# A change to a kernel

A Trainium2 kernel in raw Bass for eight cores. Each change is traced through the code before it is run; then its result is given, and at the end why.

## The inputs

From the reference program:

~~~python
D_MODEL = 2048
BATCH = 4
SEQ = 4096
DEPTH = 1
HEAD_DIM = 128
D_ATTN = D_MODEL // 2
N_ATTN_HEADS = D_ATTN // HEAD_DIM
D_GMLP = D_MODEL - D_ATTN
N_GMLP_HEADS = D_GMLP // HEAD_DIM
D_MIX = D_ATTN + D_GMLP
CHUNK = 128
Q_BLOCK = 128
D_FF = 4 * D_MODEL
EPS = 1e-6
def setup_inputs(seed: int = 0) -> dict:
    key = jax.random.key(seed)
    ks = jax.random.split(key, 20)
    L = DEPTH
    nrm = jax.random.normal
    x = nrm(ks[0], (BATCH, SEQ, D_MODEL), jnp.float32)
    norm_mix_g = 1.0 + 0.02 * nrm(ks[1], (L, D_MODEL), jnp.float32)
    w_qkv = nrm(ks[2], (L, D_MODEL, 3 * D_ATTN), jnp.float32) * D_MODEL ** -0.5
    w_f = nrm(ks[3], (L, D_MODEL, N_ATTN_HEADS), jnp.float32) * 0.1 * D_MODEL ** -0.5
    w_g = nrm(ks[4], (L, D_MODEL, 2 * D_GMLP), jnp.float32) * D_MODEL ** -0.5
    w_in = jnp.concatenate([w_qkv, w_f, w_g], axis=-1)
    b_f = jax.random.uniform(ks[5], (L, N_ATTN_HEADS), jnp.float32, 1.0, 5.0)
    gmlp_ln_g = 1.0 + 0.02 * nrm(ks[6], (L, D_GMLP), jnp.float32)
    gmlp_ln_b = 0.02 * nrm(ks[7], (L, D_GMLP), jnp.float32)
    w_s = nrm(ks[8], (L, N_GMLP_HEADS, CHUNK, CHUNK), jnp.float32) * CHUNK ** -0.5
    b_s = 1.0 + 0.1 * nrm(ks[9], (L, N_GMLP_HEADS, CHUNK), jnp.float32)
    attn_out_g = 1.0 + 0.02 * nrm(ks[10], (L, D_ATTN), jnp.float32)
    gmlp_out_g = 1.0 + 0.02 * nrm(ks[11], (L, D_GMLP), jnp.float32)
    w_out = nrm(ks[12], (L, D_MIX, D_MODEL), jnp.float32) * D_MIX ** -0.5
    norm_ffn_g = 1.0 + 0.02 * nrm(ks[13], (L, D_MODEL), jnp.float32)
    w_ff1 = nrm(ks[14], (L, D_MODEL, D_FF), jnp.float32) * D_MODEL ** -0.5
    w_ff2 = nrm(ks[15], (L, D_FF, D_MODEL), jnp.float32) * D_FF ** -0.5
    norm_final_g = 1.0 + 0.02 * nrm(ks[16], (D_MODEL,), jnp.float32)
    return {"x": x, "norm_mix_g": norm_mix_g, "w_in": w_in, "b_f": b_f,
            "gmlp_ln_g": gmlp_ln_g, "gmlp_ln_b": gmlp_ln_b, "w_s": w_s, "b_s": b_s,
            "attn_out_g": attn_out_g, "gmlp_out_g": gmlp_out_g, "w_out": w_out,
            "norm_ffn_g": norm_ffn_g, "w_ff1": w_ff1, "w_ff2": w_ff2,
            "norm_final_g": norm_final_g}
~~~

## The kernel

This version passes the check below. Parts that the changes do not touch are left out, as marked.

~~~python
import contextlib
import itertools
import numpy as np
import concourse.bass as bass
import concourse.mybir as mybir
from concourse.bass_utils import run_bass_kernel_spmd
F32 = mybir.dt.float32
BF16 = mybir.dt.bfloat16
U8 = mybir.dt.uint8
I32 = mybir.dt.int32
AF = mybir.ActivationFunctionType
ALU = mybir.AluOpType
BIG = 30000.0
EPS = 1e-6
GELU = AF.Gelu_apprx_tanh
DM = 2048
NH = 8
DFF = 8192
NCH = 4
KC = DM // 128
DA = NH * 128
EC = 2 * NH
NOWN = NCH * 512
NTOT = 2 * NOWN
DIN = 5 * DA + NH
NT = 2 * NCH
NBLK = NTOT // 128
NDG = DM // 512
NFG = DFF // 2048
NPG = NH // 4
NQC = NOWN // 512
SCALE = 1.0 / float(np.sqrt(128.0))
ORDER = list(range(NCH, NT)) + list(range(NCH))
class Arena:
    def __init__(self, nc, nbytes):
        self.nc = nc
        slab = nc.alloc_sbuf_tensor("arena", [128, nbytes], U8)
        self.base = nc.lookup_mloc(slab).addr
        self.size = nbytes
        self.off = 0
        self.n = 0
    def alloc(self, name, shape, dtype):
        nb = (4 if dtype == F32 else 2) * int(np.prod(shape[1:]))
        off = (self.off + 31) // 32 * 32
        assert off + nb <= self.size, "SBUF arena overflow at %s: %d + %d > %d" % (name, off, nb, self.size)
        self.n += 1
        t = self.nc.alloc_sbuf_tensor_at("%s_%d" % (name, self.n), list(shape), dtype, offset=self.base + off)
        self.off = off + nb
        return t
class Chain:
    def __init__(self, e, sem):
        self.e, self.sem, self.n = e, sem, 0
    def did(self, ins):
        ins.then_inc(self.sem, 1)
        self.n += 1
    def settle(self):
        self.e.wait_ge(self.sem, self.n)
def build():
    nc = bass.Bass("TRN2", target_bir_lowering=False)
    def din(name, shape):
        return nc.dram_tensor(name, list(shape), F32, kind="ExternalInput").ap()
# ... lines 62 to 67 left out
    w_ff2 = din("w_ff2", [DFF, DM])
    g1col_d = din("g1col", [128, KC])
    g2col_d = din("g2col", [128, KC])
    gfin_d = din("gfin", [1, DM])
    gacol_d = din("gacol", [128, NH])
# ... lines 73 to 78 left out
    out_d = nc.dram_tensor("out", [NOWN, DM], F32, kind="ExternalOutput").ap()
    def dscr(name, shape):
        return nc.dram_tensor(name, list(shape), BF16, kind="Internal").ap()
# ... lines 82 to 84 left out
    F_d = nc.dram_tensor("F_d", [NH, NOWN], F32, kind="Internal").ap()
# ... lines 86 to 93 left out
    def mk_piece(name, src):
        pieces[name] = (dscr("wb_" + name, [128, 16, 512]), src.rearrange("(c p) n -> p c n", p=128))
    out_names = ["out%d" % d for d in range(NDG)]
    for dg in range(NDG):
        mk_piece(out_names[dg], w_out[:, dg * 512:(dg + 1) * 512])
    for fg in range(NFG):
        for fq in range(4):
            c0 = fg * 2048 + fq * 512
# ... lines 102 to 104 left out
    cast_order = out_names + ["ff1_0_%d" % i for i in range(4)]
    for fg in range(NFG):
        if fg + 1 < NFG:
            cast_order += ["ff1_%d_%d" % (fg + 1, i) for i in range(4)]
        cast_order += ["ff2_%d_%d" % (fg, i) for i in range(4)]
# ... lines 110 to 113 left out
    def then_piece(name, by, upto, slot=None):
        if slot is None:
            slot = n_ring[0] % 3
            n_ring[0] += 1
        n_slot[slot] += 1
        ring_order.append((name, slot, n_slot[slot], by, upto))
    def pieces_in_turn(names, by):
        for name in names:
            done[by] += 4
            then_piece(name, by, done[by])
    def pieces_at_once(names, by, at, slot):
        for i, name in enumerate(names):
            then_piece(name, by, done[by] + 13 + i, slot if i == at else None)
        done[by] += 16
    pieces_at_once(out_names, "op", 3, 3)
    for tt in range(NCH):
        pieces_in_turn(["ff1_0_%d" % fq for fq in range(4)], "f1")
        for fg in range(NFG):
            if fg + 1 < NFG:
                pieces_in_turn(["ff1_%d_%d" % (fg + 1, fq) for fq in range(4)], "f1")
            if fg == NFG - 1 and tt + 1 < NCH:
                pieces_in_turn(out_names, "op")
            if fg == NFG - 1 and tt == NCH - 1:
                pieces_at_once(["ff2_%d_%d" % (fg, dg) for dg in range(NDG)], "f2", 2, 4)
            else:
                pieces_in_turn(["ff2_%d_%d" % (fg, dg) for dg in range(NDG)], "f2")
    def out_stage(tt, b):
        return (ost_last if tt == NCH - 1 else ost)[b % 2]
    def by_block(at_once):
        return [(dg, b) for b in range(4) for dg in range(NDG)] if at_once else [(dg, b) for dg in range(NDG) for b in range(4)]
    op_order = [by_block(tt == 0) for tt in range(NCH)]
    f2_order = [[by_block(tt == NCH - 1 and fg == NFG - 1) for fg in range(NFG)] for tt in range(NCH)]
    A = Arena(nc, 207 * 1024)
    ident_f = A.alloc("ident_f", [128, 128], F32)
# ... lines 148 to 152 left out
    par = A.alloc("par", [128, 4], F32)
    g1col = A.alloc("g1col", [128, KC], F32)
    g2col = A.alloc("g2col", [128, KC], F32)
    gacol = A.alloc("gacol", [128, NH], F32)
    ggcol = A.alloc("ggcol", [128, NH], F32)
    bfb = A.alloc("bfb", [128, NH], F32)
    LF = A.alloc("LF", [128, NBLK, NH], F32)
    NEGF = A.alloc("NEGF", [128, NBLK, NH], F32)
    NEGFM = A.alloc("NEGFM", [128, NBLK // 2, NH], F32)
    SSQ = A.alloc("SSQ", [128, 2, NOWN // 128], F32)
    RR = A.alloc("RR", [128, 2, NOWN // 128], F32)
# ... lines 164 to 167 left out
    W = [A.alloc("W%d" % i, [128, KC, 512], BF16) for i in range(4)]
    kst = [A.alloc("kst%d" % i, [128, 4, 512], BF16) for i in range(2)]
    Wf = A.alloc("Wf", [128, KC, NH], BF16)
    hT = [A.alloc("hT%d" % i, [128, KC, 512], BF16) for i in range(4)]
    vst_off = A.off
    vst = A.alloc("vst", [128, NH, 4, 128], BF16)
# ... lines 174 to 201 left out
    TOT = A.alloc("TOT", [128, 2 * NCH, 4, NH], F32)
    Wc = A.alloc("Wc", [128, 2 * NCH, 4, NH], F32)
    CT = A.alloc("CT", [128, 2 * NCH, NH], F32)
    PT = A.alloc("PT", [128, NCH, NH], F32)
    RUN = A.alloc("RUN", [128, NCH, NH], F32)
    BASE = A.alloc("BASE", [128, 2 * NCH, NH], F32)
    OFF = A.alloc("OFF", [128, 2 * NCH, 4, NH], F32)
    FTM = A.alloc("FTM", [128, NBLK // 2, NH], F32)
    FH = A.alloc("FH", [128, 3, NH, NBLK // 2], BF16)
    NTB, NP = 3, 6
# ... lines 212 to 218 left out
    SQ = A.alloc("SQ", [128, 512], F32)
# ... lines 220 to 233 left out
    h_off = A.off
    h2T = A.alloc("h2T", [128, KC, 512], BF16)
    A.off = h_off
    mT = A.alloc("mT", [128, EC, 512], BF16)
# ... lines 238 to 244 left out
    A.off = at_off
    xnb2 = [A.alloc("xnb2_%d" % i, [128, DM], BF16) for i in range(4)]
    A.off = at_off
    ost_last = [A.alloc("ost_last%d" % i, [128, DM], F32) for i in range(2)]
# ... lines 249 to 259 left out
    ps = [nc.alloc_psum_tensor("ps%d" % i, [128, 512], F32) for i in range(8)]
    def psb(i):
        return ps[i][:].bitcast(BF16)
    PS_T, PS_R, PS_F, PS_SQ = (0, 1), (2, 3, 4, 5), 6, 0
# ... lines 264 to 267 left out
    def then_use(kind, t, pi, b):
        by = "D" if kind in "kq" else "A"
        n_by[by] += 1
        use_no[kind, t, pi, b] = len(use_by)
        use_by.append(by)
        use_cnt.append(n_by[by])
# ... lines 274 to 291 left out
    def use_done(kind, t, pi, b):
        return use_no[kind, t, pi, b] + 1
# ... lines 294 to 297 left out
    PS_S, PS_O, PS_L = (2, 3), (4, 5), (6, 7)
    PS_S0 = (0, 1, 2, 3)
    LOOK = 3
# ... lines 301 to 303 left out
    for qi in range(NCH):
        first = len(items)
        for h in range(NH):
            kbs = []
            for j in range(qi):
                kbs += [(0, j * 4 + b, False, None) for b in range(4)]
                kbs += [(1, j * 4 + b, False, None) for b in range(4)]
            kbs += [(1, qi * 4 + b, True, None) for b in range(4)]
            kbs += [(0, qi * 4 + b, False, b) for b in range(4)]
            for n, (ext, s, masked, dg) in enumerate(kbs):
# ... lines 314 to 316 left out
    NI, NU = len(items), NH * NCH
    N0 = tile_items[0][1]
    masks_to = []
    for it in items:
        masks_to.append((masks_to[-1] if masks_to else 0) + (it[6] is not None))
    def geom(it):
        c0 = 0 if it[6] is None else it[6] * 128
        return c0, 512 - c0
    def item_at(qi, k):
        first, n = tile_items[qi]
        return first + k if 0 <= k < n else None
    def unit_ending(qi, k):
        g = item_at(qi, k)
        return items[g][0] if g is not None and unit_last[items[g][0]] == g else None
    def sums_lag(qi):
        return LOOK + (1 if qi == 0 else 2)
    def n_steps(qi):
        return tile_items[qi][1] + sums_lag(qi) + 2
# ... lines 335 to 350 left out
    M_ALL = 2 * (NFG - 1) * 16 + 16
    def m_range(tt):
        return (4 if tt == 0 else 9), M_ALL - 11
    def steps_at(tt, m, j):
        if tt + 1 >= NCH:
            return range(0)
        m0, m1 = m_range(tt)
        if m < m0 or m >= m1:
            return range(0)
        p, n = 3 * (m - m0) + j, 3 * (m1 - m0)
        return range(n_steps(tt + 1) * p // n, n_steps(tt + 1) * (p + 1) // n)
    units_through = {}
    for tt in range(NCH - 1):
        for m in range(M_ALL):
            units_through[tt, m] = [u for j in range(3) for k in steps_at(tt, m, j)
                                    for u in [unit_ending(tt + 1, k - LOOK)] if u is not None]
    with contextlib.ExitStack() as es:
        def sem(name):
            return es.enter_context(nc.semaphore(name))
        s_cast = {name: sem("cast_" + name) for name in cast_order}
        s_const, s_gconst = sem("consts"), sem("gmlp_consts")
        s_w = {name: sem("w_" + name) for name in list(w_slot) + ["f"]}
        s_ring = [sem("ring%d" % i) for i in range(5)]
        s_x = [sem("xin%d" % i) for i in range(2)]
        s_kst = [sem("kst%d" % i) for i in range(2)]
        s_Fd = sem("F_stored")
        s_vst, s_mst = sem("vst"), sem("mst")
        s_uk, s_uv, s_uq, s_uf = [[sem("unit_%s%d" % (k, i)) for i in range(2)] for k in ("k", "v", "q", "f")]
        s_ast = [sem("ast_out%d" % i) for i in range(2)]
        s_gfin, s_mT = sem("gfin"), sem("mT")
        s_x1 = [sem("x1_%d" % i) for i in range(2)]
        s_out = [sem("out%d" % i) for i in range(2)]
        s_pool0, s_cst = sem("pool_consts"), sem("dve_consts")
        s_mm, s_f, s_tr = sem("group_done"), sem("f_done"), sem("transposed")
        s_mix, s_ssq = sem("mixed"), sem("ssq_done")
        s_evD, s_evA, s_fe, s_hT = sem("emptied_dve"), sem("emptied_act"), sem("f_emptied"), sem("hT_ready")
        s_sq, s_xn, s_dv = sem("x_squared"), sem("x_normed"), sem("dve_chain")
        s_vln, s_t1, s_gm, s_sqb, s_mw, s_ssqe = sem("vln"), sem("t1"), sem("gm"), sem("gm_squared"), sem("mst_written"), sem("ssq_emptied")
        s_lfe, s_lfl, s_cum, s_FH = sem("gate_exp"), sem("gate_log"), sem("gate_cum"), sem("FH_ready")
        s_ft, s_fsb = sem("F_transposed"), sem("F_copied")
        s_S, s_T, s_P, s_M, s_PV = sem("S"), sem("T"), sem("P"), sem("P_masked"), sem("PV")
        s_acc, s_sums, s_lnl = sem("P_added"), sem("sums"), sem("ln_sums")
        s_lc, s_an, s_pl, s_SQ, s_astw, s_ssqa = sem("Lc"), sem("an"), sem("pool_chain"), sem("SQ"), sem("ast"), sem("ssqa")
        s_RR = sem("RR")
        s_op, s_ope = sem("outproj"), sem("outproj_added")
        s_f1, s_relu, s_aT = sem("ff1"), sem("relu"), sem("aT")
        s_f2, s_f2e = sem("ff2"), sem("ff2_added")
        s_h2s, s_h2n, s_tr2, s_h2T = sem("x1_squared"), sem("x1_normed"), sem("x1_transposed"), sem("h2T")
        s_fs, s_fo = sem("final_squared"), sem("final_out")
        block = es.enter_context(nc.Block())
        s_done = {"op": s_op, "f1": s_f1, "f2": s_f2}
        N_SSQ = NCH * 4
        def projections_over(e):
            e.wait_ge(s_mm, len(use_by))
            e.wait_ge(s_ssq, N_SSQ)
            e.wait_ge(s_sqb, 2 * N_SSQ)
            e.wait_ge(s_evA, n_by["A"])
            e.wait_ge(s_evD, n_by["D"])
            e.wait_ge(s_mw, 2 * N_SSQ)
            e.wait_ge(s_ssqe, 1)
            for i in range(2):
                e.wait_ge(s_kst[i], 16 * (NT + NCH))
            e.wait_ge(s_vst, 16 * NT)
            e.wait_ge(s_mst, 16 * NCH)
        @block.sync
        def _(e):
            for dst, src in ((par[:, 0:1], par_d[:]), (g1col[:], g1col_d[:]), (g2col[:], g2col_d[:]), (gacol[:], gacol_d[:]),
                             (ggcol[:], ggcol_d[:]), (bfb[:], bf_d[0:1, :].partition_broadcast(128)), (wsTf[:], wsT_d[:])):
                e.dma_start(out=dst, in_=src).then_inc(s_const, 16)
            for n in range(4 * NT):
                tt, b = ORDER[n // 4], n % 4
                src, r0 = (x_own, tt * 512) if tt < NCH else (x_ext, (tt - NCH) * 512)
                if n >= 2:
                    e.wait_ge(s_xn, n - 1)
                e.dma_start(out=xin[n % 2][:], in_=src[r0 + b * 128:r0 + (b + 1) * 128, :]).then_inc(s_x[n % 2], 16)
            e.wait_ge(s_xn, 4 * NT)
            e.wait_ge(s_tr, 8 * NT)
            for dst, src in ((lng_b[:], lng_d[0:1, :].partition_broadcast(128)), (lnb_b[:], lnb_d[0:1, :].partition_broadcast(128)),
                             (bsb[:].rearrange("p h t -> p (h t)"), bs_d[0:1, :].partition_broadcast(128))):
                e.dma_start(out=dst, in_=src).then_inc(s_gconst, 16)
            ring, last = [0], {}
            def fill_ring(upto):
                while ring[0] < min(upto, len(ring_order)):
                    name, slot, n, by, until = ring_order[ring[0]]
                    e.wait_ge(s_cast[name], 16)
                    if slot in last:
                        e.wait_ge(s_done[last[slot][0]], last[slot][1])
                    elif slot == 4:
                        e.wait_ge(s_fo, 4 * (NCH - 1))
                    e.dma_start(out=wring[slot][:], in_=pieces[name][0][:]).then_inc(s_ring[slot], 16)
                    last[slot] = (by, until)
                    ring[0] += 1
            e.wait_ge(s_fsb, 1)
            e.dma_start(out=F_d.rearrange("h (b t) -> (h b) t", t=128), in_=Fsb[:]).then_inc(s_Fd, 16)
            def load_unit(u):
                qi, h, i = u // NH, u % NH, u % 2
                over = 0 if qi == 2 else 1
                if u >= 2:
                    e.wait_ge(s_PV, unit_last[u - 2] + 1)
                if qi >= 2 and h < 2:
                    e.wait_ge(s_fo, 4 * (qi - 1))
                n = (qi + 1) * 512
                e.dma_start(out=KTu[over][i][:, :, 0:n], in_=KTs[h, :, :].rearrange("p (x t) -> p x t", x=2)[:, :, 0:n]).then_inc(s_uk[i], 16)
                e.dma_start(out=Qu[i][:], in_=QTs[h, :, qi * 512:(qi + 1) * 512]).then_inc(s_uq[i], 16)
                e.dma_start(out=Fqb[i][:], in_=F_d[h:h + 1, qi * 512:(qi + 1) * 512].partition_broadcast(128)).then_inc(s_uf[i], 16)
                e.dma_start(out=Vu[over][i][:, :, 0:4 * (qi + 1), :], in_=Vs[h].rearrange("p (x s) d -> p x s d", x=2)[:, :, 0:4 * (qi + 1), :]).then_inc(s_uv[i], 16)
            def load_merged(tt):
                if tt >= 1:
                    e.wait_ge(s_f1, 64 * tt)
                for i in range(2):
                    e.wait_ge(s_ast[i], 16 * (NH // 2) * (tt + 1))
                e.dma_start(out=mT[:], in_=MTs[:, :, tt * 512:(tt + 1) * 512].rearrange("c p t -> p c t")).then_inc(s_mT, 16)
            def load_x1(tt):
                if tt >= 1:
                    e.wait_ge(s_PV, unit_last[NH * (tt + 1) - 1] + 1)
                e.dma_start(out=x1b[tt % 2][:], in_=x_own[tt * 512:(tt + 1) * 512, :].rearrange("(b p) d -> p b d", p=128)).then_inc(s_x1[tt % 2], 16)
            def load_gfin(tt):
                n = tile_items[tt + 1][0] + tile_items[tt + 1][1]
                e.wait_ge(s_PV, n)
                e.wait_ge(s_P, n)
                e.wait_ge(s_acc, n - N0)
                e.dma_start(out=gfin_b[:], in_=gfin_d[0:1, :].partition_broadcast(128)).then_inc(s_gfin, 16)
            e.wait_ge(s_mm, use_done("u", NCH - 1, NPG - 1, 3))
            for i in range(2):
                e.wait_ge(s_kst[i], 16 * (NT + NCH))
            e.wait_ge(s_vst, 16 * NT)
            e.wait_ge(s_Fd, 16)
            load_unit(0)
            load_unit(1)
            projections_over(e)
            load_unit(2)
            load_unit(3)
            load_x1(0)
            for u in range(4, NH):
                load_unit(u)
                fill_ring(u - 3)
            load_unit(NH)
            load_unit(NH + 1)
            load_merged(0)
            pos = 4
            for tt in range(NCH):
                nxt = tt + 1 < NCH
                m0, m1 = m_range(tt)
                fill_ring(pos + 2)
                for m in range(M_ALL):
                    if nxt and tt >= 1 and m == m0 - 4:
                        load_unit(NH * (tt + 1))
                        load_unit(NH * (tt + 1) + 1)
                    if m % 4 == 3:
                        fill_ring(pos + m // 4 + 3)
                    for u in units_through[tt, m] if nxt else ():
                        if (u + 2) // NH == tt + 1:
                            load_unit(u + 2)
                    if nxt and m == m1 + 1:
                        load_x1(tt + 1)
                        load_gfin(tt)
                    if nxt and m == m1 + 4:
                        load_merged(tt + 1)
                pos += M_ALL // 4
                if nxt:
                    fill_ring(pos + 4)
                    pos += 4
                pos += 4
            fill_ring(len(ring_order))
            for i in range(2):
                e.wait_ge(s_out[i], 16 * (2 * NCH))
        @block.tensor
        def _(e):
            ring = [0]
            def piece():
                name, slot, n, by, until = ring_order[ring[0]]
                ring[0] += 1
                e.wait_ge(s_ring[slot], 16 * n)
                return wring[slot]
            def bank_free(n):
                if n >= 4:
                    e.wait_ge(s_evD if use_by[n - 4] == "D" else s_evA, use_cnt[n - 4])
            def x_transpose(oi, b, half):
                n = 8 * oi + 2 * b + half
                e.wait_ge(s_xn, 4 * oi + b + 1)
                if n >= 2:
                    e.wait_ge(s_hT, n - 1)
                for c in range(8):
                    k = half * 8 + c
                    ins = e.transpose(out=psb(PS_T[half])[:, c * 128:(c + 1) * 128], in_=xnb[b][:, k * 128:(k + 1) * 128], identity=ident_b[:])
                ins.then_inc(s_tr, 1)
            def by_feature(kind, t, pi, j, hTt):
                n = use_no[kind, t, pi, j]
                name = "%s%d" % (kind, pi)
                e.wait_ge(s_w[name], 16)
                bank_free(n)
                for c in range(KC):
                    ins = e.matmul(ps[PS_R[n % 4]][:], lhsT=W[w_slot[name]][:, c, j * 128:(j + 1) * 128], rhs=hTt[:, c, :], start=(c == 0), stop=(c == KC - 1))
                ins.then_inc(s_mm, 1)
            def by_token(kind, t, pi, b, hTt):
                n = use_no[kind, t, pi, b]
                name = "%s%d" % (kind, pi)
                e.wait_ge(s_w[name], 16)
                bank_free(n)
                for c in range(KC):
                    ins = e.matmul(ps[PS_R[n % 4]][:], lhsT=hTt[:, c, b * 128:(b + 1) * 128], rhs=W[w_slot[name]][:, c, :], start=(c == 0), stop=(c == KC - 1))
                ins.then_inc(s_mm, 1)
            def mix(g):
                e.wait_ge(s_vln, g + 1)
                for hh in range(2):
                    bank = 7 if hh == 0 else PS_F
                    if g >= 1:
                        e.wait_ge(s_t1, 2 * (g - 1) + hh + 1)
                    for j in range(4):
                        h = hh * 4 + j
                        ins = e.matmul(ps[bank][:, j * 128:(j + 1) * 128], lhsT=vln[g % 2][:, h * 128:(h + 1) * 128], rhs=wsT[:, h, :], start=True, stop=True)
                    ins.then_inc(s_mix, 1)
            def gm_squares(g):
                e.wait_ge(s_sqb, 2 * g + 2)
                for h in range(NH):
                    ins = e.matmul(ps[PS_SQ][:, g:g + 1], lhsT=sqb[:, g % 2, h, :], rhs=ones_b[:, 0:1], start=(h == 0), stop=(h == NH - 1))
                ins.then_inc(s_ssq, 1)
# ... lines 568 to 570 left out
            for oi in range(NT):
# ... lines 572 to 583 left out
                for b in range(4):
                    for c in range(KC):
                        ins = e.matmul(ps[PS_F][:, b * NH:(b + 1) * NH], lhsT=hTt[:, c, b * 128:(b + 1) * 128], rhs=Wf[:, c, :],
                                       start=(c == 0), stop=(c == KC - 1))
                ins.then_inc(s_f, 1)
            for i, (pi, t, j) in enumerate(itertools.product(range(NPG), range(NCH), range(4))):
                by_feature("q", t, pi, j, hT[t])
                if i == 7:
                    e.wait_ge(s_lfl, 1)
                    e.wait_ge(s_hT, 8 * NT)
                    e.matmul(ps[0][:, 0:NBLK * NH], lhsT=tri_f[:], rhs=LF[:].rearrange("p s h -> p (s h)"), start=True, stop=True).then_inc(s_cum, 1)
                    e.matmul(ps[1][:, 0:NBLK * NH], lhsT=ones_f[:], rhs=LF[:].rearrange("p s h -> p (s h)"), start=True, stop=True).then_inc(s_cum, 1)
                if i == 23:
                    e.wait_ge(s_FH, 1)
# ... lines 598 to 617 left out
            def S(g):
                u, n, nkb, ext, s, masked, dg = items[g]
                i, over = u % 2, (0 if u // NH == 2 else 1)
                c0, N = geom(items[g])
                if n == 0:
                    e.wait_ge(s_uk[i], 16 * (u // 2 + 1))
                    e.wait_ge(s_uq[i], 16 * (u // 2 + 1))
                logits_bank_free(s_no["S", g])
                e.matmul(ps[s_bank[s_no["S", g]]][:, 0:N], lhsT=KTu[over][i][:, ext, s * 128:(s + 1) * 128], rhs=Qu[i][:, c0:c0 + N],
                         start=True, stop=True).then_inc(s_S, 1)
            def logits_bank_free(n):
                uses = [k for k in range(n) if s_bank[k] == s_bank[n]]
                if uses:
                    kind, count = s_by[uses[-1]]
                    e.wait_ge(s_T if kind == "S" else s_lnl, count)
            def unit_sums(u):
                e.wait_ge(s_acc, unit_last[u] + 1 - N0)
                logits_bank_free(s_no["L", u])
                e.matmul(ps[s_bank[s_no["L", u]]][:], lhsT=ones_f[:], rhs=acc[u % 2][:], start=True, stop=True).then_inc(s_sums, 1)
            def PV(g):
                u, n, nkb, ext, s, masked, dg = items[g]
# ... lines 639 to 654 left out
                ins.then_inc(s_PV, 1)
            def attn_step(qi, k):
                g = item_at(qi, k)
                if g is not None:
                    S(g)
                u = unit_ending(qi, k - sums_lag(qi))
                if u is not None and qi >= 1:
                    unit_sums(u)
                g = item_at(qi, k - LOOK)
                if g is not None:
                    PV(g)
            def attn_squares(qi):
                e.wait_ge(s_SQ, qi + 1)
                for b in range(4):
                    ins = e.matmul(ps[PS_S[0]][:, b:b + 1], lhsT=SQ[:, b * 128:(b + 1) * 128], rhs=ones_f[:, 0:1], start=True, stop=True)
                ins.then_inc(s_ssqa, 1)
            e.wait_ge(s_evA, n_by["A"])
            e.wait_ge(s_t1, 2 * N_SSQ)
            e.wait_ge(s_ssqe, 1)
            for k in range(n_steps(0)):
                attn_step(0, k)
            attn_squares(0)
            def outproj(tt):
                e.wait_ge(s_mT, 16 * (tt + 1))
                e.wait_ge(s_RR, tt + 1)
                if tt >= 1:
                    e.wait_ge(s_relu, 64 * tt)
                slot = {}
                for i, (dg, b) in enumerate(op_order[tt]):
                    n = 16 * tt + i
                    pa, pg = 2 * (n % 2), 2 * (n % 2) + 1
                    if dg not in slot:
                        slot[dg] = piece()
                    if n >= 2:
                        e.wait_ge(s_ope, n - 1)
                    for c in range(NH):
                        e.matmul(ps[pa][:], lhsT=mT[:, c, b * 128:(b + 1) * 128], rhs=slot[dg][:, c, 0:512], start=(c == 0), stop=(c == NH - 1))
                    for c in range(NH):
                        ins = e.matmul(ps[pg][:], lhsT=mT[:, NH + c, b * 128:(b + 1) * 128], rhs=slot[dg][:, NH + c, 0:512], start=(c == 0), stop=(c == NH - 1))
                    ins.then_inc(s_op, 1)
                    if tt == 0 and dg == NDG - 1 and b >= 1:
                        x1_transpose(0, b - 1, 0)
                        x1_transpose(0, b - 1, 1)
            def x1_transpose(tt, b, half):
                n = 8 * tt + 2 * b + half
                e.wait_ge(s_h2n, 4 * tt + b + 1)
                if n >= 2:
                    e.wait_ge(s_h2T, n - 1)
                for c in range(8):
                    k = half * 8 + c
                    ins = e.transpose(out=psb(4 + half)[:, c * 128:(c + 1) * 128], in_=xnb2[b][:, k * 128:(k + 1) * 128], identity=ident_b[:])
                ins.then_inc(s_tr2, 1)
            def beside(tt, m, c):
                if c in (5, 10, 15):
                    for k in steps_at(tt, m, c // 5 - 1):
                        attn_step(tt + 1, k)
                if c == 15 and tt + 1 < NCH and m == M_ALL - 4:
                    attn_squares(tt + 1)
            def ff1(tt, fg, m0):
                if fg == 0:
                    e.wait_ge(s_h2T, 8 * (tt + 1))
                    e.wait_ge(s_ope, 16 * (tt + 1))
                for fq in range(4):
                    slot = piece()
                    for j in range(4):
                        n = (tt * NFG + fg) * 16 + fq * 4 + j
                        if n >= 2:
                            e.wait_ge(s_relu, n - 1)
                        for c in range(KC):
                            ins = e.matmul(ps[n % 2][:], lhsT=slot[:, c, j * 128:(j + 1) * 128], rhs=h2T[:, c, :], start=(c == 0), stop=(c == KC - 1))
                            if c == KC - 1:
                                ins.then_inc(s_f1, 1)
                            beside(tt, m0 + fq * 4 + j, c)
            def ff2(tt, fg, m0):
                e.wait_ge(s_aT, (tt * NFG + fg + 1) * 16)
                slot = {}
                for i, (dg, b) in enumerate(f2_order[tt][fg]):
                    n = (tt * NFG + fg) * 16 + i
                    if dg not in slot:
                        slot[dg] = piece()
                    if n >= 2:
                        e.wait_ge(s_f2e, n - 1)
                    for c in range(16):
                        ins = e.matmul(ps[6 + n % 2][:], lhsT=aT[fg % 2][:, c, b * 128:(b + 1) * 128], rhs=slot[dg][:, c, 0:512], start=(c == 0), stop=(c == 15))
                        if c == 15:
                            ins.then_inc(s_f2, 1)
                        beside(tt, m0 + i, c)
                    if fg == NFG - 1 and tt + 1 < NCH and 4 <= i < 12:
                        x1_transpose(tt + 1, (i - 4) // 2, (i - 4) % 2)
            outproj(0)
            x1_transpose(0, 3, 0)
            x1_transpose(0, 3, 1)
            for tt in range(NCH):
                ff1(tt, 0, 0)
                for fg in range(NFG):
                    if fg + 1 < NFG:
                        ff1(tt, fg + 1, 16 + 32 * fg)
                    if fg == NFG - 1 and tt + 1 < NCH:
                        outproj(tt + 1)
                    ff2(tt, fg, 32 + 32 * fg)
        @block.scalar
        def _(e):
            def x_square(oi, b):
                n = 4 * oi + b
                e.wait_ge(s_x[n % 2], 16 * (n // 2 + 1))
                if n >= 1:
                    e.wait_ge(s_sq, n)
                e.activation(out=junk[:], in_=xin[n % 2][:], func=AF.Square, accum_out=st4[:, b:b + 1]).then_inc(s_sq, 1)
            n_kst = [0]
            def store_kst(dst, tile, pi):
                n = n_kst[0]
                n_kst[0] += 1
                e.wait_ge(s_evD, 4 * (n + 1))
                e.dma_start(out=dst[pi * 4:(pi + 1) * 4, :, tile * 512:(tile + 1) * 512].rearrange("h p t -> p h t"), in_=kst[n % 2][:]).then_inc(s_kst[n % 2], 16)
            def from_bank(kind, t, pi, b, out, func):
                n = use_no[kind, t, pi, b]
                e.wait_ge(s_mm, n + 1)
                bank = ps[PS_R[n % 4]][:]
                e.activation(out=out, in_=bank.rearrange("p (h d) -> p h d", d=128) if kind == "v" else bank, func=func).then_inc(s_evA, 1)
            def gm_square(g):
                if g >= 2:
                    e.wait_ge(s_ssq, g - 1)
                for hh in range(2):
                    e.wait_ge(s_gm, 2 * g + hh + 1)
                    e.activation(out=sqb[:, g % 2, hh * 4:(hh + 1) * 4, :], in_=t1[hh][:], func=AF.Square).then_inc(s_sqb, 1)
            for b in range(4):
                x_square(0, b)
            for oi, tt in enumerate(ORDER):
                nxt = oi + 1 < NT
                for pi in range(NPG):
                    if nxt:
                        x_square(oi + 1, 2 * pi)
                        x_square(oi + 1, 2 * pi + 1)
# ... lines 788 to 802 left out
            def u_gelu(t, i):
                if t >= 2 and i == 0:
                    e.wait_ge(s_gm, 8 * (t - 1))
                from_bank("u", t, i // 4, i % 4, uT[t % 2][:, i, :], GELU)
            def gm_store(t):
                e.wait_ge(s_mw, 8 * (t + 1))
                e.dma_start(out=MTs[NH:2 * NH, :, t * 512:(t + 1) * 512].rearrange("h p t -> p h t"), in_=mst[:]).then_inc(s_mst, 16)
# ... lines 810 to 861 left out
            def unit_store(u):
                qi, h = u // NH, u % NH
                e.wait_ge(s_astw, u + 1)
                e.dma_start(out=MTs[h, :, qi * 512:(qi + 1) * 512], in_=ast[u % 2][:]).then_inc(s_ast[u % 2], 16)
# ... lines 866 to 868 left out
            def x1_square(tt):
                for b in range(4):
                    e.wait_ge(s_ope, 16 * tt + op_order[tt].index((NDG - 1, b)) + 1)
                    if tt >= 1:
                        e.wait_ge(s_aT, 64 * tt)
                    if tt >= 2:
                        e.wait_ge(s_fs, 4 * (tt - 1))
                    if b >= 1:
                        e.wait_ge(s_h2s, 4 * tt + b)
                    e.activation(out=junk2[:], in_=x1b[tt % 2][:, b, :], func=AF.Square, accum_out=st8[:, b:b + 1]).then_inc(s_h2s, 1)
            def beside(tt, m, j):
                if tt + 1 < NCH and m == m_range(tt)[1] + 2 and j == 0:
                    unit_store(NH * (tt + 2) - 1)
                for k in steps_at(tt, m, j):
                    attn_step(tt + 1, k)
            def relu(tt, fg, m0):
# ... lines 885 to 888 left out
                for i in range(16):
                    if tt >= 1 and fg == 0 and 1 <= i <= 4:
                        out_store(tt - 1, i - 1)
                    n = (tt * NFG + fg) * 16 + i
                    beside(tt, m0 + i, 0)
                    beside(tt, m0 + i, 1)
# ... lines 895 to 899 left out
            def final_square(tt, b):
                e.wait_ge(s_f2e, 64 * tt + 48 + f2_order[tt][NFG - 1].index((NDG - 1, b)) + 1)
                if b >= 1:
                    e.wait_ge(s_fs, 4 * tt + b)
                elif tt + 1 < NCH:
                    e.wait_ge(s_h2s, 4 * tt + 8)
                else:
                    e.wait_ge(s_aT, 64 * NCH)
                e.activation(out=junk2[:], in_=x1b[tt % 2][:, b, :], func=AF.Square, accum_out=st8[:, 8 + b:9 + b]).then_inc(s_fs, 1)
            def out_store(tt, b):
                e.wait_ge(s_fo, 4 * tt + b + 1)
                r0 = tt * 512 + b * 128
                e.dma_start(out=out_d[r0:r0 + 128, :], in_=out_stage(tt, b)[:]).then_inc(s_out[b % 2], 16)
            x1_square(0)
            for tt in range(NCH):
                for fg in range(NFG):
                    relu(tt, fg, 0 if fg == 0 else 32 * fg - 16)
                    if fg >= 1:
# ... lines 918 to 927 left out
        def _(e):
# ... lines 929 to 948 left out
            def x_norm(oi, b):
                n = 4 * oi + b
                e.wait_ge(s_sq, n + 1)
                own.did(e.tensor_scalar(out=st4[:, b:b + 1], in0=st4[:, b:b + 1], scalar1=1.0 / DM, scalar2=EPS, op0=ALU.mult, op1=ALU.add))
                own.settle()
                rsqrt(st4[:, 4 + b:5 + b], st4[:, b:b + 1], 1, None)
                if oi >= 1:
                    e.wait_ge(s_tr, 8 * (oi - 1) + 2 * b + 2)
                e.tensor_scalar(out=xnb[b][:], in0=xin[n % 2][:], scalar1=st4[:, 4 + b:5 + b], scalar2=None, op0=ALU.mult).then_inc(s_xn, 1)
            def hT_from_psum(oi):
                for b in range(4):
                    for half in range(2):
                        e.wait_ge(s_tr, 8 * oi + 2 * b + half + 1)
                        e.tensor_tensor(out=hT[oi % 4][:, half * 8:half * 8 + 8, b * 128:(b + 1) * 128],
                                        in0=psb(PS_T[half])[:, 0:1024].rearrange("p (c t) -> p c t", c=8),
                                        in1=g1col[:, half * 8:half * 8 + 8].unsqueeze(2).to_broadcast([128, 8, 128]), op=ALU.mult).then_inc(s_hT, 1)
            n_kst = [0]
            def to_kst(kind, t, pi, j):
                k = n_kst[0] // 4
                n_kst[0] += 1
                if k >= 2 and j == 0:
                    e.wait_ge(s_kst[k % 2], 16 * (k // 2))
                n = use_no[kind, t, pi, j]
                e.wait_ge(s_mm, n + 1)
                e.tensor_copy(out=kst[k % 2][:, j, :], in_=ps[PS_R[n % 4]][:]).then_inc(s_evD, 1)
# ... lines 974 to 980 left out
            e.tensor_scalar(out=par[:, 2:3], in0=par[:, 0:1], scalar1=-1.0, scalar2=BIG, op0=ALU.add, op1=ALU.mult).then_inc(s_cst, 1)
            e.tensor_tensor(out=wsT[:], in0=wsTf[:], in1=tri_f[:].unsqueeze(1).to_broadcast([128, NH, 128]), op=ALU.mult).then_inc(s_cst, 1)
            e.wait_ge(s_cst, 7)
            for b in range(4):
                x_norm(0, b)
            hT_from_psum(0)
            for oi, tt in enumerate(ORDER):
# ... lines 988 to 995 left out
                e.tensor_tensor(out=LF[:, tt * 4:(tt + 1) * 4, :], in0=ps[PS_F][:, 0:4 * NH].rearrange("p (b h) -> p b h", b=4),
                                in1=bfb[:].unsqueeze(1).to_broadcast([128, 4, NH]), op=ALU.add).then_inc(s_fe, 1)
            def gates():
                own.did(e.memset(Wc[:, :, 0, :], 0.0))
# ... lines 1000 to 1018 left out
                own.settle()
                own.did(e.tensor_tensor(out=OFF[:], in0=Wc[:], in1=BASE[:].unsqueeze(2).to_broadcast([128, 2 * NCH, 4, NH]), op=ALU.add))
                own.settle()
                own.did(e.scalar_tensor_tensor(out=NEGF[:].rearrange("p s h -> p (s h)"), in0=ps[0][:, 0:NBLK * NH], scalar=-1.0,
# ... lines 1023 to 1063 left out
            def gate_u(g):
# ... lines 1065 to 1082 left out
                for hh in range(2):
                    e.wait_ge(s_gm, 2 * g + hh + 1)
                    e.tensor_tensor(out=mst[:, hh * 4:(hh + 1) * 4, b * 128:(b + 1) * 128], in0=t1[hh][:],
                                    in1=ggcol[:, hh * 4:(hh + 1) * 4].unsqueeze(2).to_broadcast([128, 4, 128]), op=ALU.mult).then_inc(s_mw, 1)
            e.wait_ge(s_gconst, 48)
            e.wait_ge(s_Fd, 16)
# ... lines 1089 to 1121 left out
            def attn_scale(qi):
                e.wait_ge(s_ssqa, qi + 1)
                src = RR0[:, 0, qi * 4:(qi + 1) * 4]
                own.did(e.tensor_scalar(out=src, in0=ps[PS_S[0]][:, 0:4], scalar1=1.0 / DA, scalar2=EPS, op0=ALU.mult, op1=ALU.add))
                own.settle()
                rsqrt(RR[:, 0, qi * 4:(qi + 1) * 4], src, 4, s_RR)
            for k in range(n_steps(0)):
                attn_step(0, k)
            attn_scale(0)
            def beside(tt, m, j):
                for k in steps_at(tt, m, j):
                    attn_step(tt + 1, k)
            def outproj_add(tt):
                x1 = x1b[tt % 2]
                e.wait_ge(s_x1[tt % 2], 16 * (tt // 2 + 1))
                e.wait_ge(s_RR, tt + 1)
                for i, (dg, b) in enumerate(op_order[tt]):
                    n = 16 * tt + i
                    pa, pg = 2 * (n % 2), 2 * (n % 2) + 1
                    bi = tt * 4 + b
                    xs = x1[:, b, dg * 512:(dg + 1) * 512]
                    e.wait_ge(s_op, n + 1)
                    own.did(e.scalar_tensor_tensor(out=xs, in0=ps[pa][:], scalar=RR[:, 0, bi:bi + 1], in1=xs, op0=ALU.mult, op1=ALU.add))
                    own.settle()
                    e.scalar_tensor_tensor(out=xs, in0=ps[pg][:], scalar=RR[:, 1, bi:bi + 1], in1=xs, op0=ALU.mult, op1=ALU.add).then_inc(s_ope, 1)
                    if tt == 0 and b >= 1:
                        if dg == 0:
                            x1_scale(0, b - 1, 1)
                        if dg == 1:
                            x1_norm(0, b - 1)
                        if b >= 2 and dg >= 2:
                            h2T_from_psum(0, b - 2, dg - 2)
            def x1_scale(tt, b, n):
                e.wait_ge(s_h2s, 4 * tt + b + n)
                own.did(e.tensor_scalar(out=st8[:, b:b + n], in0=st8[:, b:b + n], scalar1=1.0 / DM, scalar2=EPS, op0=ALU.mult, op1=ALU.add))
                own.settle()
                rsqrt(st8[:, 4 + b:4 + b + n], st8[:, b:b + n], n, None)
            def x1_norm(tt, b):
                if b == 0 and tt >= 1:
                    e.wait_ge(s_f2, (tt * NFG - 1) * 16)
                e.tensor_scalar(out=xnb2[b][:], in0=x1b[tt % 2][:, b, :], scalar1=st8[:, 4 + b:5 + b], scalar2=None, op0=ALU.mult).then_inc(s_h2n, 1)
            def h2T_from_psum(tt, b, half):
                e.wait_ge(s_tr2, 8 * tt + 2 * b + half + 1)
                e.tensor_tensor(out=h2T[:, half * 8:half * 8 + 8, b * 128:(b + 1) * 128],
                                in0=psb(4 + half)[:, 0:1024].rearrange("p (c t) -> p c t", c=8),
                                in1=g2col[:, half * 8:half * 8 + 8].unsqueeze(2).to_broadcast([128, 8, 128]), op=ALU.mult).then_inc(s_h2T, 1)
            def square(tt, fg, i):
                n = (tt * NFG + fg) * 16 + i
                e.wait_ge(s_relu, n + 1)
                e.tensor_tensor(out=aT[fg % 2][:, i, :], in0=rtmp[n % 2][:], in1=rtmp[n % 2][:], op=ALU.mult).then_inc(s_aT, 1)
            def squares(tt, fg, m0):
                if fg == 1 and tt >= 1:
                    for i in range(2):
                        e.wait_ge(s_out[i], 16 * 2 * tt)
                if fg >= 2:
                    e.wait_ge(s_f2, (tt * NFG + fg - 1) * 16)
                for i in range(16):
                    beside(tt, m0 + i, 0)
                    if i >= 1:
                        square(tt, fg, i - 1)
                    if tt >= 1 and fg == 0 and i < 4:
                        final_out(tt - 1, i)
                    beside(tt, m0 + i, 1)
                    beside(tt, m0 + i, 2)
                square(tt, fg, 15)
            def ff2_add(tt, fg, m0):
                x1 = x1b[tt % 2]
                for i, (dg, b) in enumerate(f2_order[tt][fg]):
                    n = (tt * NFG + fg) * 16 + i
                    xs = x1[:, b, dg * 512:(dg + 1) * 512]
                    for j in range(3):
                        beside(tt, m0 + i, j)
                    e.wait_ge(s_f2, n + 1)
                    e.tensor_tensor(out=xs, in0=ps[6 + n % 2][:], in1=xs, op=ALU.add).then_inc(s_f2e, 1)
                    if tt + 1 < NCH and m0 + i == M_ALL - 3:
                        attn_scale(tt + 1)
                    if fg == NFG - 1 and tt + 1 < NCH:
                        if i == 0:
                            x1_scale(tt + 1, 0, 4)
                        elif i < 5:
                            x1_norm(tt + 1, i - 1)
                        elif i < 13:
                            h2T_from_psum(tt + 1, (i - 5) // 2, (i - 5) % 2)
                    if fg == NFG - 1 and tt == NCH - 1 and b >= 1:
                        if dg == 0:
                            final_scale(tt, b - 1, 1)
                        elif dg == 1:
                            final_out(tt, b - 1)
            def final_scale(tt, b, n):
                e.wait_ge(s_fs, 4 * tt + b + n)
                own.did(e.tensor_scalar(out=st8[:, 8 + b:8 + b + n], in0=st8[:, 8 + b:8 + b + n], scalar1=1.0 / DM, scalar2=EPS, op0=ALU.mult, op1=ALU.add))
                own.settle()
                rsqrt(st8[:, 12 + b:12 + b + n], st8[:, 8 + b:8 + b + n], n, None)
            def final_out(tt, b):
                if b == 0 and tt + 1 < NCH:
                    e.wait_ge(s_f2, 64 * (tt + 1))
                    e.wait_ge(s_gfin, 16 * (tt + 1))
                if b >= 2:
                    e.wait_ge(s_out[b % 2], 16 * (2 * tt + 1))
                e.scalar_tensor_tensor(out=out_stage(tt, b)[:], in0=x1b[tt % 2][:, b, :], scalar=st8[:, 12 + b:13 + b], in1=gfin_b[:], op0=ALU.mult,
                                       op1=ALU.mult).then_inc(s_fo, 1)
            outproj_add(0)
            for half in range(2):
                h2T_from_psum(0, 2, half)
            x1_scale(0, 3, 1)
            x1_norm(0, 3)
            for half in range(2):
                h2T_from_psum(0, 3, half)
            for tt in range(NCH):
                squares(tt, 0, 0)
                for fg in range(NFG):
                    if fg + 1 < NFG:
                        squares(tt, fg + 1, 16 + 32 * fg)
                    if fg == NFG - 1 and tt + 1 < NCH:
                        outproj_add(tt + 1)
                    ff2_add(tt, fg, 32 + 32 * fg)
                if tt + 1 < NCH:
                    final_scale(tt, 0, 4)
            final_scale(NCH - 1, 3, 1)
            final_out(NCH - 1, 3)
        @block.gpsimd
        def _(e):
            own = Chain(e, s_pool0)
            own.did(e.memset(ones_f[:], 1.0))
# ... lines 1246 to 1249 left out
            def load_w(name):
                if name in w_after:
                    e.wait_ge(s_mm, w_after[name])
                e.dma_start(out=W[w_slot[name]][:], in_=proj_src[name]).then_inc(s_w[name], 16)
            n_cast = [0]
            def cast_next():
                name = cast_order[n_cast[0]]
                if n_cast[0] >= 2:
                    e.wait_ge(s_cast[cast_order[n_cast[0] - 2]], 16)
                n_cast[0] += 1
                e.dma_start(out=pieces[name][0][:], in_=pieces[name][1]).then_inc(s_cast[name], 16)
            def cast(count, after, every):
                for i in range(count):
                    e.wait_ge(s_mm, after + i * every)
                    cast_next()
# ... lines 1265 to 1325 left out
def make_in_maps(x, norm_mix_g, w_in, b_f, gmlp_ln_g, gmlp_ln_b, w_s, b_s, attn_out_g, gmlp_out_g, w_out,
                 norm_ffn_g, w_ff1, w_ff2, norm_final_g):
    f = lambda a: np.ascontiguousarray(np.asarray(a, dtype=np.float32))
    B = x.shape[0]
    col = lambda v, n: f(np.asarray(v).reshape(n, 128).T)
    shared = {
        "w_in": f(w_in[0]), "w_out": f(w_out[0]), "w_ff1": f(w_ff1[0]), "w_ff2": f(w_ff2[0]),
        "g1col": col(norm_mix_g[0], KC), "g2col": col(norm_ffn_g[0], KC), "gfin": f(np.asarray(norm_final_g).reshape(1, DM)),
        "gacol": col(attn_out_g[0], NH), "ggcol": col(gmlp_out_g[0], NH),
        "lng": f(np.asarray(gmlp_ln_g[0]).reshape(1, -1)), "lnb": f(np.asarray(gmlp_ln_b[0]).reshape(1, -1)),
        "bs": f(np.asarray(b_s[0]).reshape(1, -1)), "bf": f(np.asarray(b_f[0]).reshape(1, -1)),
# ... lines 1337 to 1348 left out
def gather_out(results, B):
    out = np.empty((B, 2 * NCH, 512, DM), np.float32)
    for c in range(2 * B):
        b, p = divmod(c, 2)
        out[b, p::2] = np.asarray(results[c]["out"]).reshape(NCH, 512, DM)
    return out.reshape(B, 2 * NCH * 512, DM)
_NC_CACHE = {}
def kernel(**inputs):
    x = np.asarray(inputs["x"])
    B = x.shape[0]
    assert x.shape == (4, 4096, 2048)
    if "nc" not in _NC_CACHE:
        _NC_CACHE["nc"] = build()
    nc = _NC_CACHE["nc"]
    maps = make_in_maps(**inputs)
    res = run_bass_kernel_spmd(nc, maps, core_ids=list(range(2 * B)))
    return gather_out(res.results, B)
~~~

## The check

Each version is built for the chip and then run in the instruction-level simulator with its race detector on. The run must end, and the outputs must be finite and agree with the reference within bounds. A version can fail by a data race, a semaphore race, a deadlock, NaN or inf, wrong values, a read of memory that it has not written, or a refusal by the build. The simulator fills memory that was never written with NaN and refuses most reads of bytes that still belong to an earlier tile.

## Change 1, to the kernel above

~~~diff
--- before.py
+++ after.py
@@ -396,6 +396,7 @@
         s_f1, s_relu, s_aT = sem("ff1"), sem("relu"), sem("aT")
         s_f2, s_f2e = sem("ff2"), sem("ff2_added")
         s_h2s, s_h2n, s_tr2, s_h2T = sem("x1_squared"), sem("x1_normed"), sem("x1_transposed"), sem("h2T")
+        s_h2d = [sem("x1_turned%d" % b) for b in range(4)]
         s_fs, s_fo = sem("final_squared"), sem("final_out")
         block = es.enter_context(nc.Block())
         s_done = {"op": s_op, "f1": s_f1, "f2": s_f2}
@@ -460,6 +461,11 @@
                 for i in range(2):
                     e.wait_ge(s_ast[i], 16 * (NH // 2) * (tt + 1))
                 e.dma_start(out=mT[:], in_=MTs[:, :, tt * 512:(tt + 1) * 512].rearrange("c p t -> p c t")).then_inc(s_mT, 16)
+            def turn_x1(tt, b):
+                e.wait_ge(s_h2n, 4 * tt + b + 1)
+                if b == 0:
+                    e.wait_ge(s_op, 16 * (tt + 1))
+                e.dma_start(out=h2T[:, :, b * 128:(b + 1) * 128], in_=xnb2[b][:], transpose=True).then_inc(s_h2d[b], 16)
             def load_x1(tt):
                 if tt >= 1:
                     e.wait_ge(s_PV, unit_last[NH * (tt + 1) - 1] + 1)
@@ -508,7 +514,9 @@
                         load_merged(tt + 1)
                 pos += M_ALL // 4
                 if nxt:
-                    fill_ring(pos + 4)
+                    fill_ring(pos + 7)
+                    for b in range(4):
+                        turn_x1(tt + 1, b)
                     pos += 4
                 pos += 4
             fill_ring(len(ring_order))
@@ -693,11 +701,11 @@
                         ins = e.matmul(ps[pg][:], lhsT=mT[:, NH + c, b * 128:(b + 1) * 128], rhs=slot[dg][:, NH + c, 0:512], start=(c == 0), stop=(c == NH - 1))
                     ins.then_inc(s_op, 1)
                     if tt == 0 and dg == NDG - 1 and b >= 1:
-                        x1_transpose(0, b - 1, 0)
-                        x1_transpose(0, b - 1, 1)
-            def x1_transpose(tt, b, half):
-                n = 8 * tt + 2 * b + half
-                e.wait_ge(s_h2n, 4 * tt + b + 1)
+                        x1_transpose(b - 1, 0)
+                        x1_transpose(b - 1, 1)
+            def x1_transpose(b, half):
+                n = 2 * b + half
+                e.wait_ge(s_h2n, b + 1)
                 if n >= 2:
                     e.wait_ge(s_h2T, n - 1)
                 for c in range(8):
@@ -739,11 +747,9 @@
                         if c == 15:
                             ins.then_inc(s_f2, 1)
                         beside(tt, m0 + i, c)
-                    if fg == NFG - 1 and tt + 1 < NCH and 4 <= i < 12:
-                        x1_transpose(tt + 1, (i - 4) // 2, (i - 4) % 2)
             outproj(0)
-            x1_transpose(0, 3, 0)
-            x1_transpose(0, 3, 1)
+            x1_transpose(3, 0)
+            x1_transpose(3, 1)
             for tt in range(NCH):
                 ff1(tt, 0, 0)
                 for fg in range(NFG):
@@ -1165,6 +1171,10 @@
                 e.tensor_tensor(out=h2T[:, half * 8:half * 8 + 8, b * 128:(b + 1) * 128],
                                 in0=psb(4 + half)[:, 0:1024].rearrange("p (c t) -> p c t", c=8),
                                 in1=g2col[:, half * 8:half * 8 + 8].unsqueeze(2).to_broadcast([128, 8, 128]), op=ALU.mult).then_inc(s_h2T, 1)
+            def h2T_scale(tt, b):
+                e.wait_ge(s_h2d[b], 16 * tt)
+                col = h2T[:, :, b * 128:(b + 1) * 128]
+                e.tensor_tensor(out=col, in0=col, in1=g2col[:].unsqueeze(2).to_broadcast([128, KC, 128]), op=ALU.mult).then_inc(s_h2T, 2)
             def square(tt, fg, i):
                 n = (tt * NFG + fg) * 16 + i
                 e.wait_ge(s_relu, n + 1)
@@ -1200,8 +1210,8 @@
                             x1_scale(tt + 1, 0, 4)
                         elif i < 5:
                             x1_norm(tt + 1, i - 1)
-                        elif i < 13:
-                            h2T_from_psum(tt + 1, (i - 5) // 2, (i - 5) % 2)
+                        elif i in (7, 9, 11, 13):
+                            h2T_scale(tt + 1, (i - 7) // 2)
                     if fg == NFG - 1 and tt == NCH - 1 and b >= 1:
                         if dg == 0:
                             final_scale(tt, b - 1, 1)
~~~

### Trace

1. The hunks, in order.
 - Four semaphores `s_h2d[0..3]` are added.
 - SP gains `turn_x1(tt, b)`, a transposing DMA from `xnb2[b]` to `h2T[:, :, b*128:(b+1)*128]` that waits on `s_h2n` and, for b = 0, `s_op`.
 - In the SP tile loop, `fill_ring(pos + 4)` becomes `fill_ring(pos + 7)`, followed by four `turn_x1(tt + 1, b)`.
 - PE's `x1_transpose` loses its `tt` argument and serves tile 0 only. The calls inside `ff2` go, so banks 4 and 5 and `s_tr2` are used less.
 - DVE gains `h2T_scale`: it waits on `s_h2d[b]`, multiplies h2T in place by `g2col`, and adds 2 to `s_h2T`.
 - `ff2_add` calls it at i = 7, 9, 11, 13 in place of eight `h2T_from_psum` calls.

2. Tile 0. `outproj(0)` calls `x1_transpose(b - 1, 0)` and `(b - 1, 1)` for b = 1..3, and `x1_transpose(3, 0)` and `(3, 1)` follow. With n = 2b + half and `s_h2n >= b + 1`, these are the old formulas at tt = 0. The eight `h2T_from_psum(0, ...)` calls remain in `outproj_add` and after it, waiting on `s_tr2` 1..8. `s_h2T` ends at 8, so `ff1(0, 0)` passes. No call with the old three-argument signature remains in the printed lines.

3. `s_h2T` for later tiles. `h2T_scale` runs four times with +2, so the count is 16, 24, 32 after tiles 1, 2, 3. `ff1` waits on `8 * (tt + 1)`, the same numbers. The only other printed waiter is `x1_transpose`, on tile 0. An increment of 2 on a compute instruction is new here. The Trainium skill's quick reference says compute semaphores go by 1, in contrast to 16 for DMAs. It names no refusal of a larger immediate, and the same `then_inc(sem, n)` call takes a count. This stays a small doubt about the build.

4. `s_h2d`. One DMA per b per tile T = 1, 2, 3 adds 16, and `h2T_scale(T, b)` waits on `16 * T`: 16, 32, 48. Can tile 2's DMA help meet tile 1's wait? It is issued only after `s_h2n >= 8 + b + 1`, which comes from tile 2's `x1_norm`, on DVE behind tile 1's wait. At most one DMA is in flight per semaphore. The skill's DMA page says that only the full 16 means all data has landed, and each b has its own semaphore, so the count is sound.

5. Does the ring with `pos + 7` deadlock against the turns? M_ALL = 2·3·16 + 16 = 112, and 112/4 = 28 pieces go by before the four out pieces. For tt = 0, pos = 4 + 28 = 32: entries 32..35 are out0..out3 of tile 1 and 36..39 are the last ff2 pieces.
 - `fill_ring(39)` issues up to entry 38. Later entries rotate over three slots, so 36, 37, 38 wait for the out pieces 33, 34, 35 to be used. PE finishes those in `outproj(1)`, whose mT load was already issued at m = m1 + 4 = 105.
 - `turn_x1(1, 0..3)` then needs `s_h2n` up to 8, which comes from `x1_norm` at i = 1..4 in the last `ff2_add`. Order there is dg outer, so i = 0..3 uses entry 36 and i = 4 uses entry 37. Both are issued before the turns.
 - i = 7 waits for `s_h2d[0]`; by then all four `x1_norm` calls lie behind DVE. i = 7, 9, 11 use entries 37 and 38, already issued.
 - i = 12 needs entry 39. SP issues it in the next iteration's `fill_ring(pos + 2)` with pos = 40, after the turns, which wait on nothing later than i = 4.
 - The old count of 4 would have left entry 36 behind the turns; 7 avoids that.
 For tt = 1 and 2 the same offsets apply, with pos = 68 and 104. For tt = 3, `nxt` is false and no turn is issued. There is no cycle.

6. Is h2T free when the DMA writes it? h2T and mT share `h_off`. `load_merged(T)` waits `s_f1 >= 64 * T`, so all ff1 reads of the previous h2T are over. PE waits `s_mT`, reads mT in `outproj(T)`, and its last matmul raises `s_op` to `16 * (T + 1)`. `turn_x1(T, 0)` waits for precisely that; b = 1..3 are issued by SP after that wait. The mT load has landed before `s_op` can arrive. The `s_op` wait closes both overlaps.

7. xnb2 sits at `at_off`; the line that places aT there is left out, but its users fit aT[0]: 4 × 4 KiB = 16 KiB, and aT's 16 × 512 bf16 is also 16 KiB. The write waits on `s_f2 >= (tt * NFG - 1) * 16`, i.e. group fg = 2 of the previous tile. Does the DMA still read xnb2 when `square(T, 0, 0)` rewrites aT[0]? DVE itself has waited on all four `s_h2d[b]` by then, and square's `s_relu` comes later still. In the other direction, `s_h2n` per block orders each norm's completion before its DMA. Closed.

8. The scale. DVE waits for the DMA's 16 before reading the block, writes the same addresses, and raises `s_h2T`; PE reads only after 8 more. `in0` is [128, 16, 128] bf16 in SBUF and `in1` is g2col broadcast to [128, 16, 128], both from partition 0, so the quadrant hazard on two-input DVE instructions does not arise. The skill says `tensor_tensor` has no 2-port mode, so halves are not streamed concurrently, and source and destination coincide element for element. Nothing is broken here.

9. Removed PE work. Banks 4 and 5 are no longer written by transposes on tiles 1..3. The waits that go are PE's on `s_h2n` and `s_h2T` inside `ff2` and DVE's on `s_tr2` for tiles 1..3. What relied on them? xnb2's reads are now covered by `s_h2d`, and h2T's by ff1's wait. PV's later use of banks 4 and 5 meets one access fewer.

10. Legality and meaning of the DMA. It is issued from SP (HWDGE), dtype bf16, 128 partitions, destination in SBUF; the block's start of b·256 bytes keeps 32-byte alignment if the tensor is aligned, and Arena rounds to 32 relative to the slab. The four turns share one stream, SP, and no printed ACT or GpSimd DMA transposes, so the skill's two-stream corruption does not apply. There are no remote writes in the printed code. The needed value is `h2T[p, c, t] = xnb2[t, c*128 + p]`, matching `x1_transpose`. The 3-D output [128, 16, 128] for a [128, 2048] input is the natural blockwise form. The Trainium skill does not say how a 3-D destination is ordered or whether it is accepted, so this is the main uncertainty.

11. Remaining. Only four extra semaphores are taken; no SBUF is added. relu is partly left out and `rsqrt` too, but neither is altered.

12. Weighing: ordering, counts and ring progress all close. The riskiest new access is the SP DMA into h2T over mT, closed by `e.wait_ge(s_op, 16 * (tt + 1))`. What is left is builder risk: the 3-D transposed destination first, then the increment of 2. No printed line shows a failure, so a pass is expected.

Verdict before the run: it passes the check (chance of passing: 66 in 100).

### Result

The version passed the check. It also gave the right result on a Trainium2 chip.

## Why change 1 passed

A near version failed with a semaphore race:

~~~text
SemaphoreRace: DVE (I-27276) waits for semaphore $229 x1_turned >= 16, which can be met by SP (I-467) (incremented it to 16) and also by SP (I-473) (incremented it to 64): on hardware the wait may pass after either.
~~~

From that version to this one:

~~~diff
--- before.py
+++ after.py
@@ -397,5 +397,5 @@
         s_f2, s_f2e = sem("ff2"), sem("ff2_added")
         s_h2s, s_h2n, s_tr2, s_h2T = sem("x1_squared"), sem("x1_normed"), sem("x1_transposed"), sem("h2T")
-        s_h2d = sem("x1_turned")
+        s_h2d = [sem("x1_turned%d" % b) for b in range(4)]
         s_fs, s_fo = sem("final_squared"), sem("final_out")
         block = es.enter_context(nc.Block())
@@ -466,5 +466,5 @@
                 if b == 0:
                     e.wait_ge(s_op, 16 * (tt + 1))
-                e.dma_start(out=h2T[:, :, b * 128:(b + 1) * 128], in_=xnb2[b][:], transpose=True).then_inc(s_h2d, 16)
+                e.dma_start(out=h2T[:, :, b * 128:(b + 1) * 128], in_=xnb2[b][:], transpose=True).then_inc(s_h2d[b], 16)
             def load_x1(tt):
                 if tt >= 1:
@@ -1173,5 +1173,5 @@
                                 in1=g2col[:, half * 8:half * 8 + 8].unsqueeze(2).to_broadcast([128, 8, 128]), op=ALU.mult).then_inc(s_h2T, 1)
             def h2T_scale(tt, b):
-                e.wait_ge(s_h2d, 16 * (4 * (tt - 1) + b + 1))
+                e.wait_ge(s_h2d[b], 16 * tt)
                 col = h2T[:, :, b * 128:(b + 1) * 128]
                 e.tensor_tensor(out=col, in0=col, in1=g2col[:].unsqueeze(2).to_broadcast([128, KC, 128]), op=ALU.mult).then_inc(s_h2T, 2)
~~~

The easiest place to break was the completion count of the four transposing DMAs that SP issues back to back. Nothing makes one wait for the previous one's completion, and the Trainium skill's DMA page says each of the engines a DMA uses posts its own +1 when its data lands, so with several DMAs on one semaphore an intermediate total does not tell which data has landed. The near version put all four on one `s_h2d` and waited for `16 * (4 * (tt - 1) + b + 1)`. Its message shows this: DVE's wait for `x1_turned >= 16` can be met by I-467, or by I-473, which may bring the count to 64. I-473 is likely the last of the same tile's four turns. DVE could then scale a block of `h2T` that has not landed.

Here `.then_inc(s_h2d[b], 16)` with `e.wait_ge(s_h2d[b], 16 * tt)` leaves one DMA in flight per semaphore. The next tile's DMA on that semaphore waits on `s_h2n`, which DVE raises only in a later `x1_norm`, behind its own wait. The write over mT is held by `e.wait_ge(s_op, 16 * (tt + 1))`, and the issue order by `fill_ring(pos + 7)`, which issues, before SP reaches the turns, the loads of the ff2 pieces that PE needs for the results DVE adds up to its last `x1_norm`.

The trace in hindsight. The forecast was right. Step 4 decided it: one DMA in flight per semaphore, waits 16, 32, 48, which is what the near version lacked.

Step 5 recounts correctly: with the last ff2 pieces at 36..39 and four blocks each, i = 7 uses entry 37, i = 9 and 11 use entry 38, and i = 12 is the first to need entry 39.

Step 7 rested on the left-out placement of aT. The run settles the doubts of steps 3 and 10: the increment of 2 and the blockwise 3-D transposed destination are accepted and give right values, on the chip too.

To carry over. When several DMAs may be in flight together and a consumer waits for each in turn, check that each has its own semaphore and that the next increment on it is ordered behind the previous wait or behind the increments which that wait counted.
